# A change to a kernel

A Trainium2 kernel in raw Bass. Each change is traced through the code before it is run; then its result is given, and at the end why.

## The inputs

From the reference program:

~~~python
D_MODEL = 1024
BATCH = 1
SEQ = 512
DEPTH = 1
CONV_DIM = 1024
CONV_WIDTH = 3
DIFF_HEADS = 8
DIFF_HEAD_DIM = 64
DIFF_V_DIM = 2 * DIFF_HEAD_DIM
Q_BLOCK = 128
N_BUCKETS = 32
MAX_DISTANCE = 128
MEM_LEN = 256
CROSS_HEADS = 4
CROSS_HEAD_DIM = D_MODEL // CROSS_HEADS
PEER_HEADS = 8
N_KEYS = 128
N_EXPERTS = N_KEYS * N_KEYS
PEER_TOPK = 16
PEER_DK = 256
PEER_DK_HALF = PEER_DK // 2
PEER_CHUNK = 128
IN_SPLITS = [CONV_DIM, CONV_DIM, CONV_DIM,
             DIFF_HEADS * 2 * DIFF_HEAD_DIM,
             DIFF_HEADS * 2 * DIFF_HEAD_DIM,
             DIFF_HEADS * DIFF_V_DIM,
             D_MODEL, D_MODEL]
IN_COLS = sum(IN_SPLITS)
NSA_HEADS = 8
NSA_KV_HEADS = 2
NSA_HEAD_DIM = 64
NSA_REP = NSA_HEADS // NSA_KV_HEADS
CMP_BLOCK = 32
CMP_STRIDE = 16
SEL_BLOCK = 64
N_SELECT = 16
WINDOW = 512
NSA_WIDTH = NSA_HEADS * NSA_HEAD_DIM
KV_WIDTH = NSA_KV_HEADS * NSA_HEAD_DIM
GMLP_WIDTH = 256
GMLP_GROUPS = 4
GMLP_CHUNK = 128
CONV_WIDTH_2 = 256
CONV_TAPS = 31
def setup_inputs(seed=0):
    out = dict(first_inputs(seed))
    for name, value in second_inputs(seed + 1).items():
        if name != "x":
            out[name + "_2"] = value
    return out
def setup_inputs(seed=0):
    import zlib
    import numpy as np
    out = dict(_drawn_inputs(seed))
    spreads = {}
    factors = {'lambda_q1': 4.923,
     'lambda_k2': 8.0,
     'subln_g': 4.867,
     'norm_cross_g': 8.0,
     'norm_mem_g': 8.0,
     'norm_ffn_g': 8.0,
     'w_pq': 4.078,
     'sub_keys': 4.082,
     'peer_u': 4.498,
     'peer_v': 4.038,
     'mix_norm_g_2': 3.239,
     'gmlp_ln_g_2': 8.0,
     'gmlp_ln_b_2': 8.0,
     'gmlp_bs_2': 8.0,
     'conv_dw_b_2': 3.485,
     'conv_ln_g_2': 6.006,
     'conv_ln_b_2': 7.772,
     'mix_out_g_2': 3.643,
     'xattn_norm_g_2': 8.0,
     'mem_norm_g_2': 8.0,
     'ffn_norm_g_2': 4.855,
     'ffn_dw_b_2': 5.0,
     'final_norm_g_2': 2.897}
    for name, (base, spread) in spreads.items():
        noise = np.random.default_rng([zlib.crc32(name.encode()), seed]).standard_normal(out[name].shape)
        drawn = base * np.exp(spread * noise) if base else spread * noise
        out[name] = __import__('jax').numpy.asarray(drawn.astype(out[name].dtype))
    for name, factor in factors.items():
        out[name] = (out[name] * factor).astype(out[name].dtype)
    return out
~~~

## The kernel

This version passes the check below. Parts that the changes do not touch are left out, as marked.

~~~python
from contextlib import ExitStack
from itertools import islice
import numpy as np
import concourse.bass as bass
from concourse import mybir
F32 = mybir.dt.float32
U32 = mybir.dt.uint32
I32 = mybir.dt.int32
ALU = mybir.AluOpType
ACT = mybir.ActivationFunctionType
AX = mybir.AxisListType
NEG = -1e30
# ... lines 13 to 30 left out
    def __init__(self, sem, at, by=1):
        self.sem, self.at, self.by, self.n = sem, at, by, 0
    def __call__(self, *name):
        self.n += self.by
        self.at[name] = (self.sem, self.n)
# ... lines 36 to 48 left out
    def wait_ge(self, sem, value):
        if value and value > self.seen.get(sem.name, 0):
            self.seen[sem.name] = value
            self.eng.wait_ge(sem, value)
# ... lines 53 to 75 left out
class Plan:
# ... lines 77 to 80 left out
        self.pe_sums = {t: [] for t in range(4)}
# ... lines 82 to 86 left out
        self.crowded = False
# ... lines 88 to 121 left out
    def proj_tok(self, site, h, n, lean, first=0, quick=None):
# ... lines 123 to 135 left out
    def norm_steps(self, key, lean):
# ... lines 137 to 142 left out
        yield gap, "norm_sq", key
        yield 0, "norm_inv", key
        yield gap, "norm_root", key
        yield 0, "norm_out", key
    def norm(self, key, lean, cost=0):
        yield from self.norm_steps(key, lean)
        for k in range(8):
            yield (cost if k == 7 else 0), "trans", key, k, lean
        self.norming = False
    def da(self, h):
        for step in self.phase(True, (((5.0 if h == 0 else 9.0), "da", h, i) for i in range(20))):
# ... lines 154 to 160 stand in the diff
            yield from self.proj_T(site, 0, 2, False)
        yield 0, "hank_in"
        yield from self.norm_steps(("mem", 1), False)
# ... lines 164 to 171 stand in the diff
        yield from self.proj_tok("v", 0, 2, False)
        yield 0, "mark", ("da", 0)
        def memory():
            yield from self.proj_T("mk", 1, 2, False)
            yield from self.proj_tok("mv", 1, 1, False)
        yield from ((0,) + step for step in weave(self.da(0), memory()))
# ... lines 178 to 180 left out
        yield from self.proj_T("ga", 0, 2, False)
        for k in range(8):
            yield 0, "trans", ("o", 0), k, False
# ... lines 184 to 324 left out
        self.crowded = True
# ... lines 326 to 331 left out
        self.crowded = False
# ... lines 333 to 368 left out
        for kind in ("fa", "mix2"):
# ... lines 370 to 374 left out
        for kind in ("final_sq", "final_inv", "final_root", "final_out"):
# ... lines 376 to 417 left out
    def peers(self):
        late, n = [], 0
        for t in range(4):
            for c in range(128):
# ... lines 422 to 428 left out
                yield 0, "expert", t, c
                for j in late[:]:
                    if k - j >= (2 if j in self.pe_sums[j // 128] else 1):
# ... lines 432 to 443 stand in the diff
                yield (3.1 if t < 2 else 2.5), "pace"
            if t % 2:
# ... lines 446 to 448 left out
                yield 0, "total", t
    def steps(self):
        yield from (s[1:] for s in self.first_a())
        yield "banks", 6
        yield from weave(self.work(), self.peers(), self.choices())
        yield "banks", 8
        yield from (s[1:] for s in self.second(1, False))
def program(nc, I, out):
    ctx = ExitStack()
    with ctx:
        def sb(name, shape, dt=F32):
            return ctx.enter_context(nc.sbuf_tensor(name, shape, dt))
# ... lines 461 to 464 left out
        X = sb("X", [128, 4, 1024])
# ... lines 466 to 474 left out
        WK = sb("WK", [128, 8, 512])
        small = sb("small", [128, 640])
# ... lines 477 to 479 left out
        banks = [ctx.enter_context(nc.psum_tensor(f"ps{i}", [128, 512], F32)) for i in range(8)]
        scratch = nc.dram_tensor("bias_scratch", [8, 640], F32, kind="Internal")
# ... lines 482 to 485 left out
        WKF = flat(WK[:, :, :])
        def at_(o, *shape):
            n = int(np.prod(shape))
            v = BIG[:, o:o + n]
            if len(shape) == 1:
                return v
            names = "abcd"[:len(shape)]
            return v.rearrange("p (" + " ".join(names) + ") -> p " + " ".join(names), **dict(zip(names, shape)))
# ... lines 494 to 499 left out
        def half(h):
            return X[:, 2 * h:2 * h + 2, :]
        slot = [BIG[:, SLOT0 + 2048 * i:SLOT0 + 2048 * (i + 1)] for i in range(NS)]
# ... lines 503 to 510 stand in the diff
        Kt, Vt = at_(W0, 8, 256), at_(W0 + 2048, 2, 1024)
        HTm, RA, RB = (at_(W0 + 4096 + 2048 * i, 8, 256) for i in range(3))
        RC = [at_(W0 + 12288, 8, 256), at_(W0 + 10240, 8, 256)]
        O = at_(W0 + 10240, 2, 1024)
# ... lines 515 to 582 left out
        SQ = WKF[:, 0:1024]
        JUNK = at_(K0 + 4632, 256)
        Y_PARTS = ((0, 512), (512, 768), (768, 1024))
        at = Values()
        ps_of = {}
        def sem(name):
            return ctx.enter_context(nc.semaphore(name))
        pe, act, dve, pool = (Signal(sem(n), at) for n in ("pe_group", "act_result", "dve_result", "pool_result"))
        dot, gate, acc, pacc = (Signal(sem(n), at) for n in ("expert_dot", "expert_gate", "expert_sum", "expert_pe_sum"))
# ... lines 592 to 595 left out
        loads = {n: Signal(sem(n + "_loaded"), at, 16)
                 for n in ("x0", "x1", "x2", "cols", "lrow", "ln0", "ln1", "oh", "rb", "ws", "hank", "mem1", "mem2", "fg0", "fg1", "kv", "fa0", "fa1",
                           "fb0", "fb1", "w2", "vc")}
# ... lines 599 to 605 left out
        pe_sums, slot_of, slot_before = plan.pe_sums, plan.slot_of, plan.slot_before
        pe_order = [k for t in range(4) for k in pe_sums[t]]
        pe_turn = {k: n for n, k in enumerate(pe_order)}
        def follow(do):
            for kind, *args in steps:
                if kind in do:
                    do[kind](*args)
# ... lines 613 to 690 left out
        def marks(sig, name):
            def mark(key):
                at["mark", key, name] = (sig.sem, sig.n)
            return mark
        def sync_program(e, w):
# ... lines 696 to 750 left out
            def kv_in():
# ... lines 752 to 754 left out
                e.dma_start(kvt[1], kv_scratch[:, :]).then_inc(loads["kv"].sem, loads["kv"]("kv"))
# ... lines 756 to 760 left out
            def tail_store(i):
                for hh in range(2):
                    w.wait_ge(*at["fin", 1, i, hh])
# ... lines 764 to 771 stand in the diff
            e.wait_ge(*at["out", 1, 1, 1])
            e.wait_ge(*at["ebias_st"])
        def tensor_program(e, w):
            turn, held, n_banks, growing = [0], {}, [8], set()
            def bank(*name):
                while turn[0] % n_banks[0] in growing:
                    turn[0] += 1
                b = turn[0] % n_banks[0]
                turn[0] += 1
                if b in held:
                    w.wait_ge(*at[("ev",) + held[b]])
                held[b] = name
                ps_of[name] = b
                return banks[b]
            def ht(key):
                return [("ev", "tr", key, 6), ("ev", "tr", key, 7)]
            def source(site, h):
# ... lines 789 to 802 left out
                if site in ("co", "xo"):
                    layer = 1 if site == "co" else 2
                    return (HT1 if layer == 1 else HTx[h]), [("ev", "xv", layer, h, 3, 0), ("ev", "xv", layer, h, 3, 1)]
# ... lines 806 to 808 left out
                    return HTz[h], ht(("mix2", h))
# ... lines 810 to 820 stand in the diff
                w.wait_ge(*at["ident"])
                for t in range(2):
                    w.wait_ge(*at[("nrm", key, t) + ((k // 4,) if key in QUICK else ())])
                e.transpose(ps[:, 0:128], tmp[:, 0, k * 128:(k + 1) * 128], ident[:, :])
                e.transpose(ps[:, 128:256], tmp[:, 1, k * 128:(k + 1) * 128], ident[:, :]).then_inc(
                    pe.sem, pe("mm", "tr", key, k))
            def proj_T(site, h, c, m, k):
                src, ready = source(site, h)
                W = RING[:, k % 6, :].rearrange("p (k m) -> p k m", k=8)
                ps = bank(site, h, c, m)
# ... lines 831 to 836 left out
                    pe.sem, pe("mm", site, h, c, m))
                at["used", k] = (pe.sem, pe.n)
            def proj_tok(site, h, c, j, k):
# ... lines 840 to 856 left out
                        mm.then_inc(pe.sem, pe("mm", site, h, c, t))
# ... lines 858 to 877 left out
                                pe.sem, pe("mm", "dl", h, u, c))
                        else:
                            e.matmul(ps[:, 0:nk], q, Kt[pr, hd, 0:nk], start=True, stop=True).then_inc(
                                pe.sem, pe("mm", "dl", h, u, c))
# ... lines 882 to 889 left out
                    tr.then_inc(pe.sem, pe("mm", "dt", h, u))
# ... lines 891 to 907 left out
                    mm.then_inc(pe.sem, pe("mm", "dv", h, u))
# ... lines 909 to 923 left out
                             start=False, stop=True).then_inc(pe.sem, pe("mm", "xl", layer, h, u))
# ... lines 925 to 929 left out
                    e.transpose(ps[:, 128:256], x_buf(u)[:, 128:256], ident[:, :]).then_inc(pe.sem, pe("mm", "xt", layer, h, u))
# ... lines 931 to 942 left out
                            pe.sem, pe("mm", "xv", layer, h, hd, d))
# ... lines 944 to 951 left out
                mm.then_inc(pe.sem, pe("mm", "sc", h, c, t))
# ... lines 953 to 967 left out
                                mm.then_inc(pe.sem, pe("mm", "pe0", s, g))
# ... lines 969 to 977 left out
                            mm.then_inc(pe.sem, pe("mm", "c1", h, s, g))
# ... lines 979 to 989 left out
                        pe.sem, pe("mm", "kc", h, g))
                    ps = bank("vc", h, g)
                    e.matmul(ps[0:nn, 0:64], H1[pr, 1, 0:nn], W2[pr, 1, :], start=True, stop=True).then_inc(
                        pe.sem, pe("mm", "vc", h, g))
# ... lines 994 to 1009 left out
                        tr.then_inc(pe.sem, pe("mm", "nt", h, u, j))
# ... lines 1011 to 1027 left out
                             start=False, stop=True).then_inc(pe.sem, pe("mm", "nv", h, u))
# ... lines 1029 to 1041 left out
                        e.matmul(ps[:, 0:nn], q, K, start=True, stop=True).then_inc(pe.sem, pe("mm", "nl", h, u, j))
# ... lines 1043 to 1049 left out
                mm.then_inc(pe.sem, pe("mm", "gm", h, c))
# ... lines 1051 to 1056 left out
                    pe.sem, pe("mm", "ct", h, c))
# ... lines 1058 to 1070 left out
                        mm.then_inc(pe.sem, pe("mm", "dn", h, f, q))
# ... lines 1072 to 1076 left out
            def add(k):
# ... lines 1078 to 1084 left out
                if k == pe_sums[t][0] and t and pe_sums[t - 1]:
                    w.wait_ge(*at["total", t - 1])
                w.wait_ge(*at["gate", k])
                v, d = slot[slot_of[k]], DIAG[pe_turn[k] % 8]
                first, last = k == pe_sums[t][0], k == pe_sums[t][-1]
                for side in range(2):
                    for half_of in range(2):
                        rows, to = slice(64 * half_of, 64 * half_of + 64), 64 * (half_of ^ side)
                        mm = e.matmul(banks[6 + half_of][to:to + 64, :], d[rows, :],
                                      v[rows, 1024 + 512 * side:1536 + 512 * side], start=first, stop=last)
                mm.then_inc(pacc.sem, pacc("sum", k))
            def prepare():
                ps = bank("b0")
# ... lines 1098 to 1104 stand in the diff
        FINAL_AT = {"fa": 16, "fb": 522}
        def norm_start(key):
            kind, h = key[0], key[-1]
            if kind == "mix":
# ... lines 1109 to 1124 left out
        def scalar_program(e, w):
            def load(name, dst, src, *key):
                e.dma_start(dst, src).then_inc(loads[name].sem, loads[name](*key))
            def own():
                w.wait_ge(act.sem, act.n)
            def squares(key, src, n, width, o):
                for i in range(n):
# ... lines 1132 to 1134 left out
                    e.activation(SQ[:, 0:width], src(i), ACT.Square, accum_out=small[:, o + i:o + i + 1]).then_inc(
                        act.sem, act("sq", key, i))
            def root(key, v):
                w.wait_ge(*at["rec", key])
                e.activation(v, v, ACT.Sqrt).then_inc(act.sem, act("rstd", key))
            def norm_sq(key):
                n = norm_of(key)
                for name in norm_start(key):
                    w.wait_ge(*at[name])
                squares(key, lambda i: n["src"][:, i, :], 2, 1024, n["o"])
# ... lines 1145 to 1150 stand in the diff
            def quick_first(key):
                site, src = QUICK[key], norm_of(key)["src"]
                w.wait_ge(*at[{"mx": ("rec", ("o", 0)), "co": ("mm", "xt", 1, 0, 7), "ou": ("mm", "tr", ("y", 1), 7),
                               "xo": ("mm", "xt", 2, 1, 7)}[site]])
                for i in range(2):
                    w.wait_ge(*at["ev", site, key[-1], 0, i])
                    own()
                    e.activation(SQ[:, 0:512], src[:, i, 0:512], ACT.Square, accum_out=small[:, 500 + i:501 + i]).then_inc(
                        act.sem, act("sqa", key, i))
                sqrt_ahead(small[:, 500:501], key)
            def quick_sq(key):
                site, src = QUICK[key], norm_of(key)["src"]
                for i in range(2):
                    w.wait_ge(*at["ev", site, key[-1], 1, i])
                    own()
                    e.activation(SQ[:, 512:1024], src[:, i, 512:1024], ACT.Square, accum_out=small[:, 502 + i:503 + i]).then_inc(
# ... lines 1167 to 1169 left out
                    e.activation(small[:, 506 + i:507 + i], small[:, 502 + i:503 + i], ACT.Sqrt, bias=small[:, 504 + i:505 + i],
                                 scale=1.0 / 1024).then_inc(act.sem, act("rt", key, i))
            def quick_out(key):
                n = norm_of(key)
                w.wait_ge(*at["ri", key, 0])
                for j in range(2):
                    e.activation(n["tmp"][:, 0, 512 * j:512 * j + 512], n["src"][:, 0, 512 * j:512 * j + 512], ACT.Copy,
                                 scale=small[:, n["o"]:n["o"] + 1]).then_inc(act.sem, act("nrm", key, 0, j))
# ... lines 1178 to 1196 left out
                        act.sem, act("nrm", ("mix2", 1), 0))
            def tail_sq(i):
                for hh in range(2):
                    w.wait_ge(*at["ev", "dn", 1, 2 * i + hh])
                    own()
                    e.activation(SQ[:, 512 * hh:512 * hh + 512], X[:, 2 + i, 512 * hh:512 * hh + 512], ACT.Square,
                                 accum_out=small[:, 508 + 2 * i + hh:509 + 2 * i + hh]).then_inc(act.sem, act("tsq", i, hh))
# ... lines 1204 to 1207 left out
                e.activation(small[:, 520 + i:521 + i], small[:, 509 + 2 * i:510 + 2 * i], ACT.Sqrt, bias=small[:, 518 + i:519 + i],
                             scale=1.0 / 1024).then_inc(act.sem, act("trt", i))
            def norm_out(key):
                n = norm_of(key)
                o = n["o"]
                if not n["pool"]:
                    own()
                    e.activation(n["tmp"][:, 0, :], n["src"][:, 0, :], ACT.Copy, scale=small[:, o:o + 1]).then_inc(
                        act.sem, act("nrm", key, 0))
            def trans(key, k, lean):
                if key[0] == "o" or not on_act(k, lean):
                    return
                n = norm_of(key)
                w.wait_ge(*at["cols"])
# ... lines 1222 to 1235 stand in the diff
                dst, scale = place(site, h, c, m)
                for name in free_for(site, h, c):
                    w.wait_ge(*at[name])
                w.wait_ge(*at["mm", site, h, c, m])
                e.activation(dst, ps[:, 0:dst.shape[-1]], ACT.Copy, scale=scale).then_inc(act.sem, act("ev", site, h, c, m))
            def out_T(site, h, c, m, lean):
                ps = banks[ps_of[site, h, c, m]]
# ... lines 1243 to 1246 left out
                elif site == "cx":
                    w.wait_ge(*at["ev", "cx", h, c, m])
                    w.wait_ge(*at["cols"])
                    e.activation(RB[:, n, :], RA[:, n, :], ACT.Copy, scale=col("convw", 16 + n)).then_inc(
# ... lines 1251 to 1255 left out
                    e.activation(WK[:, 6 + n % 2, 0:256], ps[:, 0:256], ACT.Sigmoid).then_inc(act.sem, act("ev", site, h, c, m))
                elif site == "ga":
                    w.wait_ge(*at["mm", site, h, c, m])
                    e.activation(RC[h][:, n, :], ps[:, 0:256], ACT.Sigmoid).then_inc(act.sem, act("ev", site, h, c, m))
# ... lines 1260 to 1263 left out
                            act.sem, act("ev", site, h, c, m))
                    else:
                        e.activation(ZT[h][:, m - 2, :], ps[:, 0:256], ACT.Sigmoid).then_inc(act.sem, act("ev", site, h, c, m))
# ... lines 1267 to 1288 left out
                        e.activation(ZG[h][:, t, :], ps[:, :], ACT.Gelu_apprx_tanh).then_inc(act.sem, act("ev", site, h, c, t))
# ... lines 1290 to 1310 left out
                        act.sem, act("ev", "dt", h, u))
# ... lines 1312 to 1317 left out
                                 scale=small[:, o + 3:o + 4]).then_inc(act.sem, act("ev", "dv", h, u))
# ... lines 1319 to 1347 left out
                                 accum_out=small[:, o + 1:o + 2]).then_inc(act.sem, act("ev", "xl", layer, h, u))
# ... lines 1349 to 1359 left out
                                 ACT.Copy).then_inc(act.sem, act("ev", "xt", layer, h, u))
# ... lines 1361 to 1367 left out
                                         scale=1.0).then_inc(act.sem, act("ev", "xv", layer, h, hd, d))
# ... lines 1369 to 1386 left out
                                 scale=1.0).then_inc(act.sem, act("ev", "sc", h, c, t))
# ... lines 1388 to 1424 left out
                load(f"ln{h}", LNROW[h], bass.AP(I["rows"].tensor, 0, [[0, 128], [1, 1024]]), "lnrow", h)
# ... lines 1426 to 1436 left out
                             bias=small[pr, 300 + s:301 + s]).then_inc(act.sem, act("ev", "c1", h, s, g))
# ... lines 1438 to 1479 left out
                            act.sem, act("ev", "nt", h, u, j))
# ... lines 1481 to 1486 left out
                        act.sem, act("ev", "nv", h, u))
# ... lines 1488 to 1494 left out
            def y_sq(h, j):
# ... lines 1496 to 1500 left out
                for i in range(2):
                    own()
                    e.activation(SQ[:, 0:512] if j == 0 else JUNK, Y[h][:, i, a:b], ACT.Square,
                                 accum_out=small[:, 448 + 2 * j + i:449 + 2 * j + i]).then_inc(act.sem, act("sq", ("y", h, j), i))
# ... lines 1505 to 1510 stand in the diff
            load("ws", WS[:, :, :], I["ws"], "ws_raw")
            load("x2", X[:, 2:4, :], I["x"].rearrange("a (t p) d -> p (a t) d", p=128)[:, 2:4, :], "x", 2)
            def prepare():
                w.wait_ge(*at["lam0"])
                e.activation(lamt[:, 2:4], lamt[:, 0:2], ACT.Exp).then_inc(act.sem, act("lam1"))
# ... lines 1516 to 1528 stand in the diff
                    "nsa": nsa, "gmlp_norm": gmlp_norm, "conv_out": conv_out, "y_sq": y_sq, "y_root": y_root, "mark": marks(act, "act")})
        def vector_program(e, w):
            def own():
                w.wait_ge(dve.sem, dve.n)
            def inverse(key, v, width, eps):
                w.wait_ge(*at["sq", key, 1])
                e.tensor_scalar(v, v, 1.0 / width, eps, ALU.mult, ALU.add).then_inc(dve.sem, dve("mean", key))
                own()
                e.reciprocal(v, v).then_inc(dve.sem, dve("rec", key))
            def norm_inv(key):
                o = norm_of(key)["o"]
                inverse(key, small[:, o:o + 2], 1024, 1e-6)
            def norm_out(key):
                n = norm_of(key)
                o = n["o"]
                w.wait_ge(*at["rstd", key])
                e.tensor_scalar(n["tmp"][:, 1, :], n["src"][:, 1, :], small[:, o + 1:o + 2], None, ALU.mult).then_inc(
                    dve.sem, dve("nrm", key, 1))
            def quick_first(key):
# ... lines 1548 to 1553 stand in the diff
                    w.wait_ge(*at["rt", key, i])
                    e.reciprocal(small[:, o + i:o + i + 1], small[:, 506 + i:507 + i]).then_inc(dve.sem, dve("ri", key, i))
                at["rstd", key] = (dve.sem, dve.n)
            def quick_out(key):
                n = norm_of(key)
                own()
                for j in range(2):
                    e.tensor_scalar(n["tmp"][:, 1, 512 * j:512 * j + 512], n["src"][:, 1, 512 * j:512 * j + 512],
                                    small[:, n["o"] + 1:n["o"] + 2], None, ALU.mult).then_inc(dve.sem, dve("nrm", key, 1, j))
            def enter_inv(kind, i):
                v = small[:, ENTER_AT[kind] + i:ENTER_AT[kind] + i + 1]
                w.wait_ge(*at["esq", kind, i])
                w.wait_ge(*at["ahead", kind, i])
# ... lines 1567 to 1578 left out
                        dve.sem, dve("nrm", ("mix2", 1), 1))
# ... lines 1580 to 1592 left out
            def trans(key, k, lean):
# ... lines 1594 to 1598 left out
                ps = banks[ps_of["tr", key, k]]
                if key[0] == "o":
                    e.tensor_scalar(n["dst"][:, k, 0:256], ps[:, 0:256], col("subln"), 1.0 - LAM_INIT, ALU.mult,
                                    ALU.mult).then_inc(dve.sem, dve("ev", "tr", key, k))
# ... lines 1603 to 1613 stand in the diff
            def plain(site, h, c, m, ps):
                dst, scale = place(site, h, c, m)
# ... lines 1616 to 1618 left out
                e.tensor_scalar(dst, ps[:, 0:dst.shape[-1]], scale, None, ALU.mult).then_inc(dve.sem, dve("ev", site, h, c, m))
            def out_T(site, h, c, m, lean):
                ps = banks[ps_of[site, h, c, m]]
# ... lines 1622 to 1629 left out
                    e.tensor_tensor(RA[:, n, :], ps[:, 0:256], RA[:, n, :], ALU.mult).then_inc(dve.sem, dve("ev", site, h, c, m))
# ... lines 1631 to 1646 left out
                    e.tensor_tensor(RA[:, n, :], ps[:, 0:256], RB[:, n, :], ALU.mult).then_inc(dve.sem, dve("ev", site, h, c, m))
# ... lines 1648 to 1656 left out
                    e.tensor_tensor(RC[h][:, n, :], ps[:, 0:256], RC[h][:, n, :], ALU.mult).then_inc(dve.sem, dve("ev", site, h, c, m))
# ... lines 1658 to 1680 left out
                    at["ev", site, h, c, m] = (dve.sem, dve.n)
# ... lines 1682 to 1694 left out
            def add_max(ps, bias, L, n, o, *name):
                e.tensor_tensor_reduce(out=L[:, 0:n], in0=ps, in1=bias, scale=1.0, scalar=-3e38, op0=ALU.add, op1=ALU.max,
                                       accum_out=small[:, o:o + 1]).then_inc(dve.sem, dve("ev", *name))
                own()
            def da(h, i):
                units = da_units(h)
                u = i - 2
                if 0 <= u < 16:
# ... lines 1703 to 1710 left out
                    e.reciprocal(rr[:, :, 3], rr[:, :, 2]).then_inc(dve.sem, dve("da1", h, u))
# ... lines 1712 to 1719 left out
                if 0 <= u < 16:
                    hd, qb = units[u]
# ... lines 1722 to 1729 stand in the diff
                    if u >= 3:
                        w.wait_ge(*at["mm", "dt", h, u - 3])
                        w.wait_ge(*at["ev", "dt", h, u - 3])
                    else:
                        for q in ENGINES:
                            w.wait_ge(*at["mark", ("da", h), q])
                    for c in range(2):
                        o = 80 + 10 * (u % 4) + 4 * c
                        w.wait_ge(*at["mm", "dl", h, u, c])
                        e.tensor_tensor_reduce(out=WK[:, 2 * (u % 3) + c, 0:nk], in0=banks[ps_of["dl", h, u, c]][:, 0:nk], in1=bias,
                                               scale=1.0, scalar=3e38, op0=ALU.add, op1=ALU.min,
                                               accum_out=small[:, o:o + 1]).then_inc(dve.sem, dve("ev", "dl", h, u, c))
# ... lines 1742 to 1750 left out
                e.reciprocal(ms, ms).then_inc(dve.sem, dve("rec", ("o", h)))
# ... lines 1752 to 1755 left out
                        dve.sem, dve("nrm", ("o", h), qb))
# ... lines 1757 to 1784 left out
                            e.tensor_scalar(OT[:, 2 * hd + d, :], banks[ps_of["xv", layer, h, hd, d]][:, 0:256], 1.0, None,
                                            ALU.mult).then_inc(dve.sem, dve("ev", "xv", layer, h, hd, d))
# ... lines 1787 to 1804 left out
                                    ALU.mult).then_inc(dve.sem, dve("ev", "sc", h, c, t))
# ... lines 1806 to 1858 left out
            def gates(t, p):
# ... lines 1860 to 1866 left out
            def gate_sum(t, p):
# ... lines 1868 to 1870 left out
                e.tensor_reduce(out=z, in_=g3, axis=AX.X, op=ALU.add).then_inc(dve.sem, dve("gsum", t, p))
                own()
                e.reciprocal(z, z).then_inc(dve.sem, dve("grec", t, p))
                own()
                e.tensor_tensor(g3, g3, z.unsqueeze(2).to_broadcast([128, 2, 16]), ALU.mult).then_inc(dve.sem, dve("gw", t, p))
            def add(k):
# ... lines 1877 to 1881 left out
                elif k // 128 == 2:
# ... lines 1883 to 1904 stand in the diff
                w.wait_ge(*at["hf", t // 2, 1])
                w.wait_ge(*at["slot", k])
                e.tensor_tensor_reduce(out=u, in0=HF[:, t % 2, :], in1=u, scale=1.0, scalar=0.0, op0=ALU.mult,
                                       op1=ALU.add, accum_out=dots[:, k % 8:k % 8 + 1]).then_inc(dot.sem, dot("dot", k))
            def final_inv(tag, h):
                inverse((tag, h), small[:, FINAL_AT[tag]:FINAL_AT[tag] + 2], 1024, 1e-6)
            def final_out(tag, h):
                o = FINAL_AT[tag]
                dst, fin = (half(h), "fin1") if tag == "fa" else (OUT[h], "fin")
                w.wait_ge(*at["rstd", (tag, h)])
# ... lines 1915 to 2034 left out
            def y_scale(h):
                for j in range(3):
                    w.wait_ge(*at["rstd", ("y", h, j)])
                for i in range(2):
                    for j, (a, b) in enumerate(Y_PARTS):
                        o = 448 + 2 * j + i
                        sig = ("nrm", ("y", h), i) if j == 2 else ("yn", h, i, j)
                        e.tensor_scalar(Y[h][:, i, a:b], Y[h][:, i, a:b], small[:, o:o + 1], None, ALU.mult).then_inc(dve.sem, dve(*sig))
            def down(h, f, k, qs):
                if f == 21:
                    for q in qs:
                        w.wait_ge(*at["mm", "dn", h, f, q])
                        residual(h, q // 2, q % 2, banks[ps_of["dn", h, q]], "dn", h, q)
            def prepare():
                prepare_bias()
# ... lines 2050 to 2057 stand in the diff
                    e.tensor_tensor_reduce(out=WK[:, 5, 256 + j * 64:256 + (j + 1) * 64], in0=row(a), in1=row(b), scale=1.0,
                                           scalar=0.0, op0=ALU.mult, op1=ALU.add, accum_out=lamt[:, j:j + 1]).then_inc(
                        dve.sem, dve("lam0"))
                w.wait_ge(*at["lam1"])
# ... lines 2062 to 2072 stand in the diff
            def norm_out(key):
                n = norm_of(key)
                if n["pool"]:
                    o = n["o"]
                    w.wait_ge(*at["rstd", key])
                    e.tensor_scalar(n["tmp"][:, 0, :], n["src"][:, 0, :], small[:, o:o + 1], None, ALU.mult).then_inc(
                        pool.sem, pool("nrm", key, 0))
            def nsa(h, i):
# ... lines 2081 to 2087 left out
            def out_T(site, h, c, m, lean):
# ... lines 2089 to 2093 left out
            def expert(t, c):
# ... lines 2095 to 2097 left out
                if slot_before[k] is not None:
                    w.wait_ge(*at["sum", slot_before[k]])
# ... lines 2100 to 2103 left out
                        w.wait_ge(*at["mark", ("ffn", 0), q])
                    w.wait_ge(*at["kv_st"])
# ... lines 2106 to 2116 stand in the diff
            e.affine_select(out=ident[:, :], in_=ident[:, :], compare_op=ALU.not_equal, fill=1.0, base=0, pattern=[[-1, 128]],
                            channel_multiplier=1).then_inc(pool.sem, pool("ident"))
            e.memset(ident2[:, :], 0.0).then_inc(pool.sem, pool("ident20"))
            w.wait_ge(*at["ident20"])
            e.affine_select(out=ident2[:, :], in_=ident2[:, :], compare_op=ALU.not_equal, fill=1.0, base=0, pattern=[[-1, 64]],
                            channel_multiplier=1).then_inc(pool.sem, pool("ident21"))
# ... lines 2123 to 2131 stand in the diff
                            pattern=[[128, 4], [-16, 32]], channel_multiplier=1).then_inc(pool.sem, pool("cmpm"))
            e.affine_select(out=cmp01[:, :, :], in_=cmp01[:, :, :], compare_op=ALU.is_ge, fill=0.0, base=-31,
                            pattern=[[128, 4], [-16, 32]], channel_multiplier=1).then_inc(pool.sem, pool("cmp01"))
# ... lines 2135 to 2141 stand in the diff
            s.n = 0
        at.counted = True
# ... lines 2144 to 2235 left out
~~~

## The check

Each version is built for the chip and then run in the instruction-level simulator with its race detector on. The run must end, and the outputs must be finite and agree with the reference within bounds. A version can fail by a data race, a semaphore race, a deadlock, NaN or inf, wrong values, a read of memory that it has not written, or a refusal by the build. The simulator fills memory that was never written with NaN and refuses most reads of bytes that still belong to an earlier tile. The race detector takes semaphore waits and drains, with what follows from them, as order. Queue order serves between TensorE's matmuls and transposes, except in the row-tile case below; on another engine it does not order a compute instruction's write after an earlier compute instruction's read, whatever the distance. It also counts as data races, when nothing orders them, two engines on one PSUM bank and 32-partition quadrant, reads included; two matmuls from different row tiles of one tiling mode into one bank and quadrant; and two Pool instructions in which different Q7 cores both read or both write the same 16 partitions, the cores being counted from each operand's start partition. A wait on an engine's compute instruction covers its earlier compute instructions. Most reads of SBUF or PSUM bytes last written under another tensor's name are refused, padding included.

## Change 1, to the kernel above

~~~diff
--- before.py
+++ after.py
@@ -154,7 +154,10 @@
             self.norming = h == 1 and step[3] >= 18
             yield step
     def mixer_0(self):
-        yield from self.norm(("mix", 0), False)
+        for kind in ("start_sq", "start_inv", "start_out"):
+            yield 0, kind
+        for k in range(8):
+            yield 0, "trans", ("mix", 0), k, False
         yield 0, "prepare"
         yield 0, "mem_in", 1
         for site in ("cc", "cx"):
@@ -164,8 +167,6 @@
         yield from self.proj_T("cb", 0, 2, False)
         for k in range(8):
             yield 0, "trans", ("mem", 1), k, False
-        for hd in range(8):
-            yield 0, "bias", hd
         yield 0, "bias_out"
         for site in ("cv", "gc", "q", "k"):
             yield from self.proj_T(site, 0, 2, False)
@@ -432,12 +433,16 @@
                         late.remove(j)
                         yield 0, "add", j
                 late.append(k)
-                if self.crowded:
+                if t == 3 and c >= 121:
+                    pass
+                elif self.crowded:
                     self.pe_sums[t].append(k)
                 elif not self.norming and (self.light or (1, 3) not in self.chosen):
                     n += 1
                     if n % 3 if self.light else n % 2:
                         self.pe_sums[t].append(k)
+                if t == 3 and c == 125:
+                    yield 0, "pe_total"
                 if c == 1 and t % 2:
                     yield 0, "total", t - 1
                     self.reached.add(f"total{t - 1}")
@@ -503,8 +508,7 @@
         LROW = WK[:, 7, 0:256]
         oh = WKF[0:32, 5 * 512:5 * 512 + 640]
         ebias = WKF[0:8, 1024:1664]
-        flip = WK[:, 4, 0:128]
-        RE, hank = at_(0, 8, 512), at_(4096, 8, 512)
+        RE = at_(0, 8, 512)
         lamt = small[:, 64:72]
         nlam = lamt[:, 5:6]
         UC = small[:, 240:256].rearrange("p (m n) -> p m n", m=8)
@@ -764,8 +768,7 @@
                     e.dma_start(out[0, (2 + i) * 128:(3 + i) * 128, 512 * hh:512 * hh + 512],
                                 OUT[1][:, i, 512 * hh:512 * hh + 512]).then_inc(stored["out"].sem, stored["out"]("out", 1, i, hh))
             xv = I["x"].rearrange("a (t p) d -> p (a t) d", p=128)
-            for t in range(2):
-                e.dma_start(X[:, t, :], xv[:, t, :]).then_inc(loads[f"x{t}"].sem, loads[f"x{t}"]("x", t))
+            e.dma_start(X[:, 0, :], xv[:, 0, :]).then_inc(loads["x0"].sem, loads["x0"]("x", 0))
             e.dma_start(cols[:, :], I["cols"]).then_inc(loads["cols"].sem, loads["cols"]("cols"))
             follow({"chunk": chunk, "keys": keys, "cmp_in": cmp_in, "heads_out": heads_out, "da": da,
                     "kv_out": kv_out, "kv_in": kv_in, "store": store, "tail_store": tail_store})
@@ -810,11 +813,6 @@
                 if site == "ou":
                     return YT[h], ht(("y", h))
                 return HTu, ht(("ffn2", h))
-            def bias(hd):
-                ps = bank("bias", hd)
-                w.wait_ge(*at["hank"])
-                w.wait_ge(*at["flip"])
-                e.matmul(ps[:, :], flip, hank[:, hd, :], start=True, stop=True).then_inc(pe.sem, pe("mm", "bias", hd))
             def trans(key, k, lean):
                 tmp = norm_of(key)["tmp"]
                 ps = bank("tr", key, k)
@@ -1098,7 +1096,7 @@
                 w.wait_ge(*at["oh"])
                 w.wait_ge(*at["rb"])
                 e.matmul(ps[0:8, 0:512], rb[:, :], oh[:, 0:512], start=True, stop=True).then_inc(pe.sem, pe("mm", "b0"))
-            follow({"prepare": prepare, "bias": bias, "trans": trans, "proj_T": proj_T, "proj_tok": proj_tok, "da": da, "cross": cross,
+            follow({"prepare": prepare, "trans": trans, "proj_T": proj_T, "proj_tok": proj_tok, "da": da, "cross": cross,
                     "scores": scores, "cmp1": cmp1, "cmp2": cmp2, "nsa": nsa, "gmlp": gmlp, "conv_out": conv_out,
                     "down": down, "add": add, "banks": rotate, "mark": marks(pe, "pe")})
         ENTER_AT = {"fa": 524, "mix2": 526}
@@ -1145,6 +1143,18 @@
             def norm_root(key):
                 o = norm_of(key)["o"]
                 root(key, small[:, o:o + 2])
+            def start_sq():
+                w.wait_ge(*at["one"])
+                e.activation(small[:, 516:517], small[:, 517:518], ACT.Sqrt).then_inc(act.sem, act("ahead", "start"))
+                w.wait_ge(*at["x", 0])
+                e.activation(SQ[:, 0:1024], X[:, 0, :], ACT.Square, accum_out=small[:, 0:1]).then_inc(act.sem, act("sq", "start", 0))
+            def start_inv():
+                for i in range(2):
+                    w.wait_ge(*at["rec", "start", i])
+                    e.activation(small[:, i:i + 1], small[:, i:i + 1], ACT.Sqrt).then_inc(act.sem, act("rstd", "start", i))
+            def start_out():
+                own()
+                e.activation(O[:, 0, :], X[:, 0, :], ACT.Copy, scale=small[:, 0:1]).then_inc(act.sem, act("nrm", ("mix", 0), 0))
             def sqrt_ahead(cell, *name):
                 own()
                 e.activation(small[:, 516:517], cell, ACT.Sqrt).then_inc(act.sem, act("ahead", *name))
@@ -1222,14 +1232,8 @@
                 w.wait_ge(*at["mm", "tr", key, k])
                 e.activation(n["dst"][:, k, 0:256], banks[ps_of["tr", key, k]][:, 0:256], ACT.Copy, scale=col(n["g"], k)).then_inc(
                     act.sem, act("ev", "tr", key, k))
-            def bias(hd):
-                if hd % 2 == 0:
-                    w.wait_ge(*at["mm", "bias", hd])
-                    e.activation(RE[:, hd, :], banks[ps_of["bias", hd]][:, :], ACT.Copy, scale=-1.0).then_inc(
-                        act.sem, act("ev", "bias", hd))
             def bias_out():
-                w.wait_ge(*at["ev", "bias", 6])
-                w.wait_ge(*at["ev", "bias", 7])
+                w.wait_ge(*at["hank"])
                 e.dma_start(heads[:, :, :].rearrange("h p n -> p h n")[:, :, 256:768], RE).then_inc(
                     stored["bias"].sem, stored["bias"]("bias_st"))
             def plain(site, h, c, m, ps):
@@ -1505,6 +1509,7 @@
             def y_root(h):
                 for j in range(3):
                     root(("y", h, j), small[:, 448 + 2 * j:450 + 2 * j])
+            load("x1", X[:, 1, :], I["x"].rearrange("a (t p) d -> p (a t) d", p=128)[:, 1, :], "x", 1)
             load("lrow", LROW, bass.AP(I["rows"].tensor, 1024, [[0, 128], [1, 256]]), "rows")
             load("oh", oh[:, :], I["onehot"], "oh")
             load("rb", rb[:, :], I["rel_bias"], "rb")
@@ -1516,13 +1521,11 @@
                 w.wait_ge(*at["ev", "b0"])
                 w.wait_ge(*at["ebias"])
                 e.dma_start(scratch[:, :], ebias[:, 0:640]).then_inc(stored["ebias"].sem, stored["ebias"]("ebias_st"))
-            def hank_in():
-                w.wait_ge(*at["ebias_st"])
-                load("hank", hank, bass.AP(scratch, 0, [[1, 128], [640, 8], [1, 512]]), "hank")
-            follow({"prepare": prepare, "hank_in": hank_in, "norm_sq": norm_sq, "norm_root": norm_root, "norm_out": norm_out, "trans": trans,
+            follow({"prepare": prepare, "norm_sq": norm_sq, "norm_root": norm_root, "norm_out": norm_out, "trans": trans,
                     "quick_first": quick_first, "quick_sq": quick_sq, "quick_out": quick_out, "tail_sq": tail_sq,
+                    "start_sq": start_sq, "start_inv": start_inv, "start_out": start_out,
                     "enter_sq": enter_sq, "enter_root": enter_root, "enter_out": enter_out,
-                    "bias": bias, "bias_out": bias_out, "out_T": out_T, "out_tok": out_tok,
+                    "bias_out": bias_out, "out_T": out_T, "out_tok": out_tok,
                     "da": da, "da_norm": da_norm, "mem_in": mem_in, "cross": cross, "gain_in": gain_in, "keys": keys,
                     "scores": scores, "gates": gates, "expert": expert, "final_in": final_in, "final_sq": final_sq,
                     "final_root": final_root, "nsa_gate": nsa_gate, "cmp_in": cmp_in, "cmp1_out": cmp1_out, "cmp2_out": cmp2_out,
@@ -1548,6 +1551,20 @@
                 w.wait_ge(*at["sqa", key, 1])
                 e.tensor_scalar(small[:, 504:506], small[:, 500:502], 1.0 / 1024, 1e-6, ALU.mult, ALU.add).then_inc(
                     dve.sem, dve("nb", key))
+            def start_sq():
+                w.wait_ge(*at["x", 1])
+                e.tensor_tensor_reduce(out=O[:, 1, :], in0=X[:, 1, :], in1=X[:, 1, :], scale=1.0, scalar=0.0, op0=ALU.mult,
+                                       op1=ALU.add, accum_out=small[:, 1:2]).then_inc(dve.sem, dve("sq", "start", 1))
+            def start_inv():
+                for i in (1, 0):
+                    v = small[:, i:i + 1]
+                    w.wait_ge(*at["sq", "start", i])
+                    e.tensor_scalar(v, v, 1.0 / 1024, 1e-6, ALU.mult, ALU.add).then_inc(dve.sem, dve("mean", "start", i))
+                    own()
+                    e.reciprocal(v, v).then_inc(dve.sem, dve("rec", "start", i))
+            def start_out():
+                w.wait_ge(*at["rstd", "start", 1])
+                e.tensor_scalar(O[:, 1, :], X[:, 1, :], small[:, 1:2], None, ALU.mult).then_inc(dve.sem, dve("nrm", ("mix", 0), 1))
             def quick_inv(key):
                 o = norm_of(key)["o"]
                 for i in range(2):
@@ -1603,11 +1620,6 @@
                 else:
                     e.tensor_scalar(n["dst"][:, k, 0:256], ps[:, 0:256], col(n["g"], k), None, ALU.mult).then_inc(
                         dve.sem, dve("ev", "tr", key, k))
-            def bias(hd):
-                if hd % 2:
-                    w.wait_ge(*at["mm", "bias", hd])
-                    e.tensor_scalar(RE[:, hd, :], banks[ps_of["bias", hd]][:, :], -1.0, None, ALU.mult).then_inc(
-                        dve.sem, dve("ev", "bias", hd))
             def residual(h, t, c, ps, *name):
                 d = X[:, 2 * h + t, c * 512:(c + 1) * 512]
                 e.tensor_tensor(d, ps[:, :], d, ALU.add).then_inc(dve.sem, dve("ev", *name))
@@ -1722,8 +1734,7 @@
                     nk = (qb + 1) * 128
                     if h == 0:
                         bias = RE[:, hd, (3 - qb) * 128:512]
-                        for m in (6, 7):
-                            w.wait_ge(*at["ev", "bias", m])
+                        w.wait_ge(*at["hank"])
                     else:
                         bias = HK[hd % 3][:, 256 + (3 - qb) * 128:768]
                         w.wait_ge(*at["hk", hd])
@@ -1883,22 +1894,28 @@
                     w.wait_ge(*at["ev", "co", 1, 1, 1])
                 w.wait_ge(*at["gate", k])
                 w.wait_ge(acc.sem, acc.n)
+                if t == 3 and k % 128 >= 121:
+                    w.wait_ge(*at["pe_total"])
                 e.scalar_tensor_tensor(out=X[:, t, :], in0=slot[slot_of[k]][:, 1024:2048], scalar=acts[:, k % 8:k % 8 + 1],
                                        in1=X[:, t, :], op0=ALU.mult, op1=ALU.add).then_inc(acc.sem, acc("sum", k))
+            def sums_in(t, *name):
+                w.wait_ge(acc.sem, acc.n)
+                w.wait_ge(*at["sum", pe_sums[t][-1]])
+                for half_of in range(2):
+                    rows = slice(64 * half_of, 64 * half_of + 64)
+                    for side in range(2):
+                        to = 64 * (half_of ^ side)
+                        d = X[rows, t, 512 * side:512 * side + 512]
+                        e.tensor_tensor(d, banks[6 + half_of][to:to + 64, :], d, ALU.add).then_inc(dve.sem, dve(*name))
+                    at["ev", "experts", 6 + half_of] = (dve.sem, dve.n)
+            def pe_total():
+                sums_in(3, "pe_total")
             def total(t):
                 w.wait_ge(*at["sum", 128 * t + 127])
-                w.wait_ge(acc.sem, acc.n)
-                if pe_sums[t]:
-                    w.wait_ge(*at["sum", pe_sums[t][-1]])
-                    for half_of in range(2):
-                        rows = slice(64 * half_of, 64 * half_of + 64)
-                        for side in range(2):
-                            to = 64 * (half_of ^ side)
-                            d = X[rows, t, 512 * side:512 * side + 512]
-                            e.tensor_tensor(d, banks[6 + half_of][to:to + 64, :], d, ALU.add).then_inc(dve.sem, dve("total", t))
-                        at["ev", "experts", 6 + half_of] = (dve.sem, dve.n)
+                if t == 3:
+                    at["total", t] = (acc.sem, acc.n)
                 else:
-                    at["total", t] = (acc.sem, acc.n)
+                    sums_in(t, "total", t)
             def expert(t, c):
                 k = 128 * t + c
                 u = slot[slot_of[k]][:, 0:1024]
@@ -2050,8 +2067,8 @@
                 prepare_lambda()
             def prepare_bias():
                 w.wait_ge(*at["mm", "b0"])
-                e.tensor_copy(ebias[:, 0:512], banks[ps_of["b0",]][0:8, 0:512]).then_inc(dve.sem, dve("ev", "b0"))
-                e.memset(ebias[:, 512:640], NEG).then_inc(dve.sem, dve("ebias"))
+                e.tensor_scalar(ebias[:, 0:512], banks[ps_of["b0",]][0:8, 0:512], -1.0, None, ALU.mult).then_inc(dve.sem, dve("ev", "b0"))
+                e.memset(ebias[:, 512:640], -NEG).then_inc(dve.sem, dve("ebias"))
             def prepare_lambda():
                 w.wait_ge(*at["rows"])
                 for j, (a, b) in enumerate((("lq1", "lk1"), ("lq2", "lk2"))):
@@ -2062,11 +2079,12 @@
                 e.tensor_tensor(lamt[:, 4:5], lamt[:, 3:4], lamt[:, 2:3], ALU.subtract).then_inc(dve.sem, dve("lam2"))
                 own()
                 e.tensor_scalar(lamt[:, 5:6], lamt[:, 4:5], -LAM_INIT, None, ALU.add).then_inc(dve.sem, dve("lam"))
-            follow({"prepare": prepare, "norm_inv": norm_inv, "norm_out": norm_out, "trans": trans, "bias": bias, "out_T": out_T,
+            follow({"prepare": prepare, "norm_inv": norm_inv, "norm_out": norm_out, "trans": trans, "out_T": out_T,
                     "quick_first": quick_first, "quick_inv": quick_inv, "quick_out": quick_out, "tail_out": tail_out,
+                    "start_sq": start_sq, "start_inv": start_inv, "start_out": start_out,
                     "enter_inv": enter_inv, "enter_out": enter_out,
                     "out_tok": out_tok, "da": da, "da_norm": da_norm, "cross": cross, "gain": gain, "scores": scores, "top": top, "cand": cand, "pick": pick,
-                    "gates": gates, "gate_sum": gate_sum, "expert": expert, "add": add, "total": total,
+                    "gates": gates, "gate_sum": gate_sum, "expert": expert, "add": add, "pe_total": pe_total, "total": total,
                     "final_inv": final_inv, "final_out": final_out, "cmp1_out": cmp1_out, "cmp2_out": cmp2_out, "nsa": nsa, "gmlp": gmlp,
                     "conv_out": conv_out, "gmlp_norm": gmlp_norm, "y_inv": y_inv, "y_scale": y_scale, "down": down, "mark": marks(dve, "dve")})
         def gpsimd_program(e, w):
@@ -2106,11 +2124,16 @@
                 e.indirect_dma_start(out=slot[i], out_offset=None, in_=I["uv"],
                                      in_offset=bass.IndirectOffsetOnAxis(ap=IDX[:, t, c:c + 1], axis=0)).then_inc(
                     slot_in[i].sem, slot_in[i]("slot", k))
+            def hank_in():
+                w.wait_ge(*at["ebias_st"])
+                for p in range(128):
+                    e.dma_start(RE[p:p + 1, :, :], bass.AP(scratch, 127 - p, [[1, 1], [640, 8], [1, 512]])).then_inc(
+                        loads["hank"].sem, loads["hank"]("hank"))
+            e.memset(small[:, 517:518], 1.0).then_inc(pool.sem, pool("one"))
             e.memset(ident[:, :], 0.0).then_inc(pool.sem, pool("ident0"))
             e.memset(cmask[:, :], 0.0).then_inc(pool.sem, pool("cmask0"))
             e.memset(cmpm[:, :, :], 0.0).then_inc(pool.sem, pool("cmpm0"))
             e.memset(cmp01[:, :, :], 1.0).then_inc(pool.sem, pool("cmp010"))
-            e.memset(flip, 0.0).then_inc(pool.sem, pool("flip0"))
             e.iota(iota16[:, :], [[1, 16]], base=0, channel_multiplier=0, allow_small_or_imprecise_dtypes=True).then_inc(
                 pool.sem, pool("iota"))
             w.wait_ge(*at["ident0"])
@@ -2123,9 +2146,6 @@
             w.wait_ge(*at["ident21"])
             e.affine_select(out=ident2[:, :], in_=ident2[:, :], compare_op=ALU.not_equal, fill=1.0, base=-64, pattern=[[-1, 64]],
                             channel_multiplier=1).then_inc(pool.sem, pool("ident2"))
-            w.wait_ge(*at["flip0"])
-            e.affine_select(out=flip, in_=flip, compare_op=ALU.not_equal, fill=1.0, base=-127, pattern=[[1, 128]],
-                            channel_multiplier=1).then_inc(pool.sem, pool("flip"))
             e.affine_select(out=cmask[:, :], in_=cmask[:, :], compare_op=ALU.is_ge, fill=NEG, base=384, pattern=[[-1, 512]],
                             channel_multiplier=1).then_inc(pool.sem, pool("cmask"))
             e.affine_select(out=cmpm[:, :, :], in_=cmpm[:, :, :], compare_op=ALU.is_ge, fill=NEG, base=-31,
@@ -2135,7 +2155,7 @@
             w.wait_ge(*at["ws_raw"])
             e.affine_select(out=WS[:, :, :], in_=WS[:, :, :], compare_op=ALU.is_ge, fill=0.0, base=0, pattern=[[0, 4], [1, 128]],
                             channel_multiplier=-1).then_inc(pool.sem, pool("ws"))
-            follow({"norm_out": norm_out, "nsa": nsa, "out_T": out_T, "expert": expert, "mark": marks(pool, "pool")})
+            follow({"hank_in": hank_in, "norm_out": norm_out, "nsa": nsa, "out_T": out_T, "expert": expert, "mark": marks(pool, "pool")})
         for engine_program in (tensor_program, vector_program, scalar_program, gpsimd_program, sync_program):
             engine_program(Counting(), Waits(Counting()))
         for s in signals:
~~~

### Trace

1. Hunks in order.
   - `mixer_0`: the `("mix", 0)` norm becomes `start_sq/inv/out` plus eight `trans`; the `bias` steps are dropped.
   - `peers`: t = 3, c ≥ 121 is kept out of `pe_sums`; `pe_total` is yielded at t = 3, c = 125.
   - `flip` and `hank` buffers go; `RE` stays at BIG[0:4096].
   - `x1` moves from the sync queue to the scalar queue.
   - PE loses `bias`.
   - Scalar gains `start_*` on `small` cells 0, 1, 516, 517, on SQ and on O; `bias_out` waits `hank`.
   - Scalar `hank_in` goes.
   - Vector gains `start_*`, loses `bias`; `da` waits `hank`.
   - Vector `add` gains a wait on `pe_total`; `sums_in` and `pe_total` are new; `total(3)` only records `acc`.
   - `prepare_bias` negates.
   - Pool gains `hank_in` (128 DMAs) and the memset of cell 517, and loses `flip`.

2. `start_sq`. Does the Sqrt on cell 517 read unwritten bytes? Pool writes `e.memset(small[:, 517:518], 1.0)` and signals `one`; scalar does `w.wait_ge(*at["one"])` first. Square then reads X[:, 0, :] after `("x", 0)`. SQ is WKF[0:1024]; `ebias` is WKF[1024:1664] and `oh` starts at 2560, so they do not overlap. Closed.

3. `start_inv`. Vector runs i = 1, then 0. Each trip waits `("sq", "start", i)`, does mean, `own()`, reciprocal, and signals `rec`. The trip for i = 1 waits on vector's own accumulator write, which is needed because the Trainium skill says a same-engine read-after-write on VectorE is not made safe by DRAIN. Scalar takes i = 0, then 1, after `rec`, and takes Sqrt in place. There is no cycle: vector i = 0 needs only scalar's Square, which precedes scalar's `rec` waits.

4. `start_out`. Scalar `own()` covers its Sqrt on cell 0. Vector waits `("rstd", "start", 1)`, then overwrites O[:, 1, :], whose junk product was already waited for through `("sq", "start", 1)`. Both signal `("nrm", ("mix", 0), t)`, the names that PE `trans` waits for. That `norm_of(("mix", 0))["tmp"]` is O stands in lines left out.

5. Bias indexing. Before: hank[q, hd, j] = scratch[hd, q + j], flip gave q = 127 − p, and the copy was scaled by −1. After: DMA p reads from offset 127 − p with steps 640 and 1, and `scratch` holds negated values. For p = 0, j = 511 the column is 638 < 640; for p = 127, j = 0 it is 0; for p = 64 it begins at 63. The tail is `-NEG`, which equals the former −1 × NEG. The values agree.

6. `hank` counts. Each of the 128 DMAs adds 16, and the `Signal` rewrites `at["hank"]` every time, so the final value is 2048, the complete sum. All in-flight DMAs share one semaphore, which the Trainium skill warns about for intermediate values; here only the full count is waited on, so no partial completion can satisfy it. `bias_out` and vector `da` both wait it. Source order: Pool waits `ebias_st`, the full count of the scratch store. Whether BIG[0:4096] has an earlier user at that time lies in lines left out.

7. Does removing `bias` drop an order that others need? `RE`'s readers now wait `hank` directly; the removed PSUM bank turns took their evictions with them, and `bank()` keys off `held`, so no name is left pointing at a missing `ev`. The moved `x1` load signals `("x", 1)` as before. Closed.

8. `peers`, final trips, with k taken as 128t + c (its assignment is left out, but `add` and `expert` use that form). Expert c = 120 is k = 504 and may be a PE sum; c = 121 is k = 505 and is never put in `pe_sums`. The loop yields an `add` for j when k − j ≥ 2 for a PE sum, else ≥ 1.
   - At c = 122 (k = 506): PE j = 504 has 506 − 504 = 2, so `add 504`; then j = 505 has difference 1, so `add 505`.
   - At c = 123: `add 506`. At c = 124: `add 507`. At c = 125: `add 508`, and after `late.append(509)`, `pe_total`.
   - At c = 126: `add 509`.
   So four vector adds, 505 to 508, are yielded before `pe_total`.

9. What do those adds wait for? Vector `add` has `if t == 3 and k % 128 >= 121: w.wait_ge(*at["pe_total"])`. For k = 505, k % 128 = 121, so the condition holds. The only increment under that name is `dve(*name)` in `sums_in(3, "pe_total")`, called from vector's own `pe_total`. `follow` runs steps in their order, so that instruction stands after `add 505` in the same vector stream.

10. Could the wait vanish? `Waits.wait_ge` emits it when `value > self.seen`. The counting run fills `at` with the `dve` count after `pe_total`'s four adds, then `s.n = 0` resets for the real run. Vector's seen value at `add 505` can only come from counts already issued, which are lower, so the wait is emitted. The four `dve` increments that would meet it are behind it on the in-order vector queue, and the `dve` semaphore is raised only by vector. Could `weave` reverse the two? Both come from the single generator `peers`, in sequence. Could the `add` go to PE instead? 505 is kept out of `pe_sums`. The wait can never be met.

11. `sums_in` itself: the last PE sum of t = 3 is at c ≤ 120, and its `add` was yielded at c = 122 at the latest, so the `sum` it waits on does not depend on the stuck adds. `total(3)` waits `("sum", 511)`, later still. Neither releases `add 505`.

12. Weighing. The start norm and the rewritten bias close on printed lines; the earlier use of RE's region is undecided and only a possibility. The wait in `add 505` on an increment that vector issues four adds later holds on every schedule: vector stops there, Pool then starves on slots, and the rest follows. The forecast is a hang late in the expert loop of t = 3.

Verdict before the run: it deadlocks (chance of passing: 4 in 100).

### Result

The version deadlocked.

~~~text
DeadlockException: Deadlock detected!
simulate(): machine quiescent with 67 timeline(s) still parked — deadlock:
  core 0 I-12945: parked on SemWait { wait: SyncWait { sync_type: semaphore, id: 104, ant_name: Some("expert_dot"), wait_mode: sem_ge_imm, wait_value: Some(508), wait_reg: None }, receive_overhead_ns: 8 }
  core 0 I-18857: parked on SemWait { wait: SyncWait { sync_type: semaphore, id: 102, ant_name: Some("dve_result"), wait_mode: sem_ge_imm, wait_value: Some(1795), wait_reg: None }, receive_overhead_ns: 7 }
[cut]
~~~

## Trying a fix

Steps 8 to 10 found this. `expert_dot` 508 is expert 507's dot, which vector issues only after the stuck `add 505`; `dve_result` 1795 is likely its `pe_total` wait. The wait must start at 509, the first add after that step; `acc` already orders 505 to 508 before it.

~~~diff
--- before.py
+++ after.py
@@ -1895,5 +1895,5 @@
                 w.wait_ge(*at["gate", k])
                 w.wait_ge(acc.sem, acc.n)
-                if t == 3 and k % 128 >= 121:
+                if t == 3 and k % 128 >= 125:
                     w.wait_ge(*at["pe_total"])
                 e.scalar_tensor_tensor(out=X[:, t, :], in0=slot[slot_of[k]][:, 1024:2048], scalar=acts[:, k % 8:k % 8 + 1],
~~~

Adds 505 to 508 no longer wait on a later instruction. `sums_in` waits for `acc.n`, which covers 508, and 509 waits for `pe_total`; 510 and 511 follow through `acc`, so every update of X[:, 3, :] is ordered and `total(3)` covers the PE sums. The run already passed the start norm and bias. What remains is a fault in the tail after the experts that the hang hid. Chance of passing: 91 in 100.

The patched version passed the check.

The pass confirms that the late start of the wait removes the hang and that the four earlier adds are ordered without it. The patch cures the fault: `sums_in` still folds the PE sums in once, and adds 509 to 511 still follow it. It gives up no printed overlap and no part of the change. Yielding `pe_total` in `peers` after `add 504` and ahead of `add 505`, with the wait left at 121, would be another place. The hung run compared no outputs, so it had only run past the start norm and the bias; wrong values there could also have remained, and it is the pass that clears them. The patched version was not run on a chip.

## Why change 1 failed

The code decides this case: an in-order engine cannot wait for an increment that stands later in its own stream, and the order of that stream is the order in which `peers` yields the steps. Before the change, `add` had no such wait, and `total(t)` added the PE sums only after the tile's last sum.

A chip would hang too (not run): the Trainium skill's PSUM page gives VectorE a strict FIFO queue, so the later increment cannot overtake the wait.

The trace in hindsight. The forecast was right, and steps 8 to 10 decided it.

Step 4 (that `tmp` is O) and step 6 (earlier users of RE's region) rested on left-out lines, as did the form of k in step 8. "Pool then starves on slots" in step 12 is a guess that the message does not show, and "four adds later" there counts `add 505` itself: 506 to 508 stand between it and `pe_total`. The patched version keeps the start norm and the `hank` loads, so its pass settles those doubts for the checker.

To carry over. When an engine's instruction gains a wait on an increment that the same engine makes, list the yielded steps with their lags and check that the producing step comes before the first waiting one.
